# A change to a kernel

A Trainium2 kernel in raw Bass. Each change is traced through the code before it is run; then its result is given, and at the end why.

## The inputs

From the reference program:

~~~python
D_MODEL = 1024
BATCH = 1
SEQ = 512
DEPTH = 2
MIX_WIDTH = D_MODEL
A_HEADS = 4
A_HEAD_DIM = MIX_WIDTH // 2 // A_HEADS
A_WIDTH = A_HEADS * A_HEAD_DIM
B_HEADS = 4
B_HEAD_DIM = MIX_WIDTH // 2 // B_HEADS
B_WIDTH = B_HEADS * B_HEAD_DIM
IN_AB = A_WIDTH + 2 * B_WIDTH
CONV_WIDTH = 31
POOL_WINDOWS = (2, 4, 8, 16)
C_GROUPS = len(POOL_WINDOWS)
C_GROUP_DIM = D_MODEL // C_GROUPS
D_FF = int(math.ceil((8 * D_MODEL / 3) / 256) * 256)
N_EVEN = (DEPTH + 1) // 2
N_ODD = DEPTH // 2
RMS_EPS = 1e-6
LN_EPS = 1e-5
GRID_W = 64
CTX_LEN = 256
N_MIXERS = 2
BLOCK = 128
WINDOW = 128
HEAD_DIM = 64
A_HEADS_2 = D_MODEL // HEAD_DIM
A_KV_HEADS = max(1, A_HEADS_2 // 8)
B_HEADS_2 = D_MODEL // (2 * HEAD_DIM)
D_FF_2 = 4 * D_MODEL
N_MOD = 6
ROPE_BASE = 10000.0
SUBLN_EPS = 1e-5
NEG_INF = -1e30
DEEPNORM_ALPHA = (2 * DEPTH) ** 0.25
DEEPNORM_BETA = (8 * DEPTH) ** -0.25
N_A_LAYERS = (DEPTH + 1) // 2
N_B_LAYERS = DEPTH // 2
_drawn_inputs = setup_inputs
def setup_inputs(seed=0):
    out = dict(first_inputs(seed))
    for name, value in second_inputs(seed + 1).items():
        if name != "x":
            out[name + "_2"] = value
    return out
def setup_inputs(seed=0):
    import zlib
    import numpy as np
    out = dict(_drawn_inputs(seed))
    spreads = {}
    factors = {'conv_b': 3.7,
     'conv_ln_b': 7.282,
     'ctx_2': 3.409,
     'b_ada_2': 3.13,
     'a_wq_2': 5.403,
     'a_wk_2': 5.316,
     'a_sink_2': 8.0,
     'b_lq1_2': 64.0,
     'b_lk1_2': 64.0,
     'b_lq2_2': 8.0,
     'b_lk2_2': 64.0,
     'b_subln_g_2': 8.0}
    for name, (base, spread) in spreads.items():
        noise = np.random.default_rng([zlib.crc32(name.encode()), seed]).standard_normal(out[name].shape)
        drawn = base * np.exp(spread * noise) if base else spread * noise
        out[name] = __import__('jax').numpy.asarray(drawn.astype(out[name].dtype))
    for name, factor in factors.items():
        out[name] = (out[name] * factor).astype(out[name].dtype)
    return out
~~~

## The kernel

This version passes the check below. Parts that the changes do not touch are left out, as marked.

~~~python
import math
from contextlib import ExitStack
import numpy as np
import concourse.bass as bass
import concourse.mybir as mybir
F32 = mybir.dt.float32
F32R = mybir.dt.float32r
BF16 = mybir.dt.bfloat16
ALU = mybir.AluOpType
ACT = mybir.ActivationFunctionType
AX_X = mybir.AxisListType.X
P = 128
D = 1024
KT = D // P
T = 512
C = 256
TT = T + C
# ... lines 18 to 22 left out
DH = 64
# ... lines 24 to 41 left out
SCALE = DH ** -0.5
# ... lines 43 to 47 left out
Q_TILES = [*range(QT, NTT), *range(QT)]
UNITS = [(g, e, n, h) for g in range(2) for e in range(2) for n in Q_TILES for h in range(4)]
N_UNITS = len(UNITS)
LEAD = 3
# ... lines 52 to 61 left out
X_CTX = [(0, T), (T, C)]
# ... lines 63 to 79 left out
B_KV = B_FF[1] + FF_BLOCKS
B_WQA = B_KV + 2
# ... lines 82 to 100 left out
SPLITS = [0]
# ... lines 102 to 122 left out
def build(nc, ins, out):
    ctx = ExitStack()
    with ctx:
# ... lines 126 to 147 left out
        shared.update(pair0=("x0", 16), pair1=("x1", 16), pair_used=("sig", 4))
        shared.update(context=("csilu", 4), context_hi=("csm", 2), context_res=("pf", 4), context_out=("u", 4))
# ... lines 150 to 171 left out
        def sem(name):
            name = shared.get(name, (name, 0))[0]
            if name not in sems:
                sems[name] = ctx.enter_context(nc.semaphore(name))
            return sems[name]
        def when(name, count):
            return sem(name), count + shared.get(name, (name, 0))[1]
        def block_used(b):
            return when("w_used", 2 * b + 2)
        def z_ready(engine, bank):
            if bank in (4, 7):
                engine.wait_ge(*when("w_used", 2 * B_POOL + (1 if bank == 4 else 2)))
            else:
                engine.wait_ge(*when("map_done", 1 if bank in (0, 2, 6) else 2 if bank in (1, 3) else 3))
        X = sb("X", [P, KT, TT])
# ... lines 187 to 196 left out
        tmp = sb("tmp", [P, 4, TT])
# ... lines 198 to 222 left out
        sm = sb("sm", [P, 8, 8])
# ... lines 224 to 260 left out
        ending = nc.alloc_sbuf_tensor_at("ending", [P, 2, 4, 2 * P], F32R, offset=arena_at + 4 * HALVES_END)
        arow, at = carve(HALVES_END + 4 * T, 2, 256)
        band = nc.alloc_sbuf_tensor_at("band", [P, 4, BANDW], F32R, offset=arena_at + 4 * at)
        edge = nc.alloc_sbuf_tensor_at("edge", [P, 4, 2, EDGE], F32R, offset=arena_at + 4 * (at + 4 * BANDW))
        icnt, at = carve(at + 4 * BANDW + 8 * EDGE, 4, 2 * EDGE)
        assert at <= ARENA - KT * CSIL - ADA_GROUP - 2
        O, O_END = carve(0, KT, TT)
        cosq, at = carve(HALVES_END, T)
# ... lines 269 to 274 stand in the diff
        ptA0, at = carve(O_END, 5, T)
        assert at <= H_END
        kd, at = carve(base, 2, TT)
        vA, at = carve(at, NTT, P)
        q01 = nc.alloc_sbuf_tensor_at("q01", [P, 2, TT], F32R, offset=arena_at + 4 * H_END)
        q23 = nc.alloc_sbuf_tensor_at("q23", [P, 2, TT], F32R, offset=arena_at + 4 * at)
        assert at + 2 * TT <= ARENA
        ptA1 = nc.alloc_sbuf_tensor_at("ptA1", [P, 5, T], F32, offset=Ahi_at)
        ptA = [ptA0, ptA1]
        qs = [q23[:, 0, :], q23[:, 1, :], q01[:, 0, :], q01[:, 1, :], *(Ahi[:, 4 + h, :] for h in range(4))]
        swapB = tmp[:, 2:4, 0:T]
        probB = [tmp[:, 0, :], tmp[:, 2, :], std[:, :]]
        probB2 = [tmp[:, 1, :], tmp[:, 3, :]]
# ... lines 288 to 299 left out
        def square(h):
# ... lines 301 to 304 left out
            return tmp[:, h - EARLY, 0:T].rearrange("p (a n) -> p a n", a=2)
# ... lines 306 to 309 left out
        ps = ctx.enter_context(nc.psum_tensor("ps", [P, 8, 512], F32))
        psf = ps[:, :, :].rearrange("p b n -> p (b n)")
# ... lines 312 to 325 left out
        def k_turned(m):
            assert QK_BANKS[3 + 2 * m] == QK_BANKS[2 + 2 * m] + 1
            return psf[:, QK_BANKS[2 + 2 * m] * 512:QK_BANKS[2 + 2 * m] * 512 + TT]
        def norm_scale(name, c0, n):
            return psf[:, RSTD[name] * 512 + c0:RSTD[name] * 512 + c0 + n]
        def keys(n):
            return [*range(*window(n)), *range(QT, NTT)]
        def scores_at(u, n):
            mid = 2 * (u % 2) * 512 + 512
            return mid if len(keys(n)) == 4 else mid + C - len(keys(n)) * P
# ... lines 336 to 342 left out
        def _(sp):
# ... lines 344 to 371 left out
            for half in range(2):
                part = slice(half * HALF, (half + 1) * HALF)
                sp.wait_ge(*when("w_split", SPLITS[B_WOUT] + half + 1))
# ... lines 375 to 415 left out
        def _(pool):
            def split(s, half, loaded, nth):
                part = slice(half * HALF, (half + 1) * HALF)
                pool.wait_ge(*when(f"raw{s}{half}", loaded))
                pool.sem_inc(sem("w_turn"), 1)
                pool.tensor_scalar(whi[:, s, part], raw[:, s, part], 1.0, 1.0, ALU.mult, ALU.mult).then_inc(sem("w_hi"), 1)
                pool.wait_ge(*when("w_hi", nth))
                pool.tensor_tensor(wlo[:, s, part], raw[:, s, part], whi[:, s, part], ALU.subtract).then_inc(sem("w_split"), 1)
# ... lines 424 to 498 left out
            for half in range(2):
# ... lines 500 to 503 left out
                pool.wait_ge(*when("w_hi", SPLITS[b] + half + 1))
                pool.tensor_tensor(w9lo[:, part], w9[:, part], w9hi[:, part], ALU.subtract).then_inc(sem("w_split"), 1)
# ... lines 506 to 513 left out
            for u in range(N_UNITS):
                pool.wait_ge(*when("denA", u + 1))
                prob = probA[u % 4][:, 1:1 + len(keys(UNITS[u][2])) * P]
                pool.tensor_scalar(prob, prob, sm[:, u % 8, 2:3], 1.0, ALU.mult, ALU.mult).then_inc(sem("pA"), 1)
# ... lines 518 to 554 left out
        def _(pe):
            def product(dst, cols, b, off, rhs, k, kn):
                mm = None
                for w, part in ((whi, 0), (whi, 1), (wlo, 0)):
                    for c, (c0, n) in enumerate(cols):
                        mm = pe.matmul(dst[c], w[:, b % RING, off:off + P], rhs(k, part, c0, n),
                                       start=(k == 0 and w is whi and part == 0), stop=(k == kn - 1 and w is wlo))
                return mm
            def a_rhs(k, part, c0, n):
# ... lines 564 to 566 left out
            def columns(name, blocks, cols, dsts, ready=None):
                for k in range(KT):
                    if ready:
                        pe.wait_ge(*when(ready, k + 1))
                    for n, (ws, at) in enumerate(blocks):
                        if k % 4 == 0:
                            pe.wait_ge(*when("w_split", ws + (k // 4 + 1 if len(blocks) == 1 else k // 2 - n + 1)))
# ... lines 574 to 595 left out
            def norm_squares(name, cols):
                for k in range(KT):
                    pe.wait_ge(*when(f"{name}_sq", k + 1))
                    quarters(SQUARES[name], cols, tmp[:, k % 4, :], k).then_inc(sem(f"{name}_sum"), 1)
# ... lines 600 to 611 left out
            def dense(name, b0, cols, ready, first=0):
                slots = 8 // len(cols)
                dst = [[ps[:, (j % slots) * len(cols) + c, 0:n] for c, (_, n) in enumerate(cols)] for j in range(8)]
                blocks = [(SPLITS[b0 + i], b0 + i) for i in range(4)]
                for i in ((0, 2, 3) if ready else range(first, 4)):
                    both = bool(ready) and i == 0
                    if 2 * i + 2 > slots:
                        pe.wait_ge(*when(f"{name}_evac", 2 * i + 2 - slots))
                    columns(f"{name}_done", blocks[i:i + 1 + both], cols, dst[2 * i:], ready if both else None)
# ... lines 621 to 677 left out
            def wout(tiles, first, end):
                for j in tiles:
                    b = B_WOUT + j // 2
                    for k in range(first, end):
                        pe.wait_ge(*when("mix_out", k + 1))
                        if k % 4 == 0 or k == first:
                            pe.wait_ge(*when("w_split", SPLITS[b] + k // 4 + 1))
# ... lines 685 to 758 left out
            def down_job(name, i, ws, at, m, rhs, cols, slots):
                if m % 4 == 0:
                    pe.wait_ge(*when("w_split", ws + (m // 4 + 1)))
# ... lines 762 to 810 left out
            def pool_squares(k):
                pe.wait_ge(*when("n3_sq", k + 1))
                for t in range(QT):
                    mm = pe.matmul(ps[32 * t:32 * t + 32, 7, 0:P], ones[:, 0:32], tmp[:, k % 4, t * P:(t + 1) * P],
# ... lines 815 to 820 left out
            def pool_features(g, tiles):
                for t in tiles:
                    for k in range(2):
                        for a, w in ((Ahi, whi), (Alo, whi), (Ahi, wlo)):
                            at = g // 2 * HALF + k * 512 + g % 2 * 256
                            mm = pe.matmul(psf[:, t * D + g * 256:t * D + (g + 1) * 256], a[:, 2 * g + k, t * P:(t + 1) * P],
# ... lines 827 to 839 left out
            for g in range(4):
                for k in (2 * g, 2 * g + 1):
                    pool_squares(k)
                if g % 2 == 0:
                    pe.wait_ge(*when("w_split", SPLITS[B_POOL] + g // 2 + 1))
# ... lines 845 to 864 left out
            norm_squares("n4", X_ONLY)
            swiglu(1, "ff1", "n4_out")
            norm_squares("n5", X_ONLY)
            pe.wait_ge(*when("context_out", 1))
            columns("kvA_done", [(SPLITS[B_KV], B_KV)], X_CTX, [[ps[:, 4, :], ps[:, 5, 0:C]], [ps[:, 6, :], ps[:, 7, 0:C]]], "n5_out")
            pe.wait_ge(*when("w_split", SPLITS[B_KV + 2]))
            for k in range(KT):
# ... lines 872 to 886 stand in the diff
                mm = pe.transpose(psf[:, 4 * 512 + t * P:4 * 512 + (t + 1) * P], vT[:, t * P:(t + 1) * P], ident[:, :])
# ... lines 888 to 894 stand in the diff
                ends = [k for k in (ks[0], ks[-3]) if k != n] if n < QT else []
                high, low = kh[g], kl[g]
                pe.matmul(psf[:, at - 1:at], sink_rows[:, :], sink_parts[:, 8 * g + 4 * e + h:8 * g + 4 * e + h + 1], start=True,
                          stop=True, skip_group_check=True)
                cut = len(ks) * P - C
                def of_keys(part, first, last):
                    if len(ks) == 4:
                        k = part[:, 2 * P:TT] if n else part.rearrange("p (s c) -> p s c", c=C)[:, 0:3:2, :]
                        return pe.matmul(psf[:, at:at + 512], q, k, start=first, stop=last, skip_group_check=True)
                    mm = pe.matmul(psf[:, at + cut:at + cut + C], q, part[:, T:TT], start=first, stop=last, skip_group_check=True)
                    if n < QT:
                        mm = pe.matmul(psf[:, at:at + cut], q, part[:, ks[0] * P:ks[0] * P + cut], start=first, stop=last,
# ... lines 907 to 909 left out
                for k in ends:
                    a = at + (k - ks[0]) * P
                    pe.matmul(psf[:, a:a + P], maskb[:, 0, :], maskb[:, 1 if k < n else 2, :], start=False,
                              stop=False, skip_group_check=True)
                return of_keys(low, False, True)
            def turned(u, t):
                at = (4 + u % 2) * 512 + t * P if t < 4 else 7 * 512
                return psf[:, at:at + P]
            def window_turn(u):
                ks = keys(UNITS[u][2])
                pe.wait_ge(*when("pA", u + 1))
                pe.wait_ge(*when("ptA", u + 1))
                for t in range(len(ks)):
                    if t == 4:
                        pe.wait_ge(*when("ptA", u + 2))
                    mm = pe.transpose(turned(u, t), probA[u % 4][:, 1 + t * P:1 + (t + 1) * P], ident[:, :])
                mm.then_inc(sem("turnA"), 1)
            def window_values(four, part):
                g, _, n, _ = UNITS[4 * four]
                ks = keys(n)
                if part == 0:
                    pe.wait_ge(*when("ptA", 4 * four + 6))
                    pe.wait_ge(*when("oA", four + 1))
                for t in range(len(ks)):
                    if t // 2 == part:
                        heads = ptA[four % 2][:, t, :].rearrange("p (a h q) -> p h a q", a=2, h=2)
                        for h in range(2):
                            mm = pe.matmul(ps[DH * h:DH * h + DH, 6, 0:2 * P], vA[:, ks[t], DH * g:DH * g + DH], heads[:, h],
                                           start=(t == 0), stop=(t == len(ks) - 1), skip_group_check=True)
                        if t == len(ks) - 1:
                            mm.then_inc(sem("oA_done"), 1)
            pe.wait_ge(*when("maskb", 2))
            pe.wait_ge(*when("sink", 9))
# ... lines 943 to 948 stand in the diff
                        if e == 0 and h == 0:
                            pe.wait_ge(*when("ks", g + 1))
                        pe.wait_ge(*when("qs", 8 * g + 4 * e + h + 1))
                    pe.wait_ge(*when("sA_free", u + 1))
                    window_scores(u, g, e, n, h).then_inc(sem("sA"), 1)
                if LEAD <= u < N_UNITS + LEAD:
                    window_turn(u - LEAD)
                four, part = divmod(u - LEAD - 4, 4)
                if four >= 0 and part < 3:
                    window_values(four, part)
            dense("woA", B_WOA, X_CTX, "OA_split")
            pe.wait_ge(*when("woA_evac", 5))
            layernorm("l1", X_CTX, "woA_evac", 0)
            def mlp(l, name, cols, ready):
# ... lines 963 to 965 left out
                def up(i, at, more, ready=None):
                    columns(f"{name}_up", [(more + SPLITS[at], at)], cols, dsts, ready)
                def down(i, at, more, slot):
                    pe.wait_ge(*when(f"{name}_h", 2 * i + 2))
                    for m in range(KT):
                        down_job(name, i, more + SPLITS[at], at, m, h_rhs(slot), cols, slots)
# ... lines 972 to 981 left out
            mlp(0, "ml0", X_CTX, "l1_out")
            layernorm("l2", X_CTX, "ml0_dfree", 8 * ML_IT)
            def diff_turn(u, unit):
# ... lines 985 to 987 left out
                for t in range(NTT):
                    mm = pe.transpose(psf[:, turn_at(u) + t * P:turn_at(u) + (t + 1) * P], probB[u % 3][:, t * P:(t + 1) * P],
# ... lines 990 to 998 left out
            pe.sem_inc(sem("turnB"), 3)
            pe.sem_inc(sem("oB_done"), 1)
            def query_product(st, m):
                if m == 0:
                    pe.wait_ge(*when("sB_free", 16 * st + 2))
                    pe.wait_ge(*when("w_split", 6 * st + SPLITS[B_QKV + 1]))
                for k in range(KT):
                    if m == 0:
                        pe.wait_ge(*when("l2_out", k + 1))
                    mm = product([ps[:, QK_BANKS[m], :]], [(0, T)], B_QKV, k * 256 + m * P, a_rhs, k, KT)
                done(mm, "qkB_done", m == 1)
            def key_products(st):
                pe.wait_ge(*when("aT", 8 * st + 1))
                pe.wait_ge(*when("w_split", 6 * st + SPLITS[B_QKV + 2]))
# ... lines 1013 to 1021 left out
            def diff_step(st, last):
# ... lines 1023 to 1033 left out
                pe.wait_ge(*when("w_split", 6 * st + SPLITS[B_QKV + 3]))
# ... lines 1035 to 1099 left out
            for k in range(KT):
                pe.wait_ge(*when("OB_split", k + 1))
                for n in range(2):
                    if k % 4 == 0:
                        pe.wait_ge(*when("w_split", SPLITS[B_WOB + n] + k // 4 + 1))
# ... lines 1105 to 1129 left out
        def _(act):
            def copy(dst, src, scale=1.0):
                return act.activation(dst, src, ACT.Copy, scale=scale)
            def norm_squares(name, src, ready, before, each, width):
                act.preload_act_table(ACT.Sqrt)
                for k in range(KT):
# ... lines 1136 to 1141 left out
                    act.activation(tmp[:, k % 4, 0:width], src[:, k, 0:width], ACT.Square).then_inc(sem(f"{name}_sq"), 1)
            def norm_std(name, width, eps):
                act.wait_ge(*when(f"{name}_sum", KT))
                act.activation(roots[:, 0:width // 4], ps[:, SQUARES[name], 0:width // 4], ACT.Sqrt, scale=1.0 / D,
                               bias=epsr[:, eps:eps + 1]).then_inc(sem(f"{name}_std"), 1)
            def split_hi(name, src, ready, each, width):
                for k in range(KT):
                    act.wait_ge(*when(ready, each * (k + 1)))
                    copy(Ahi[:, k, 0:width], src(k)).then_inc(sem(f"{name}_hi"), 1)
# ... lines 1151 to 1157 left out
            def split_hi_modulated(name, use, cols):
                for nth, part in enumerate(PASSES[name]):
                    for k in range(KT):
                        act.wait_ge(*when(f"{name}_m", len(part) * (nth * KT + k + 1)))
                        for c in part:
                            c0, n = cols[c]
                            mm = act.activation(Ahi[:, k, c0:c0 + n], tmp[:, k % 4, c0:c0 + n], ACT.Identity,
                                                bias=s2[:, use, k, c:c + 1])
                        mm.then_inc(sem(f"{name}_hi"), 1)
            def layernorm(name, cols, use):
                width = sum(n for _, n in cols)
                act.wait_ge(*when(f"{name}_part", 1))
                copy(means[:, 0:width // 4], ps[:, PARTS[name], 0:width // 4]).then_inc(sem(f"{name}_parts"), 1)
# ... lines 1171 to 1175 left out
                for k in range(KT):
                    act.wait_ge(*when(f"{name}_y", k + 1))
                    act.activation(X[:, k, 0:width], X[:, k, 0:width], ACT.Identity,
                                   bias=v("ln2_b", KT + k)).then_inc(sem(f"{name}_res"), 1)
# ... lines 1180 to 1182 left out
            act.activation(lamt[:, 2:4], lamt[:, 0:2], ACT.Exp).then_inc(sem("lam"), 1)
            for t, j in enumerate((2, 3, 6, 7)):
# ... lines 1185 to 1188 left out
                act.activation(tmp[:, t, 0:T], ps[:, j, :], ACT.Sigmoid).then_inc(sem("sig"), 1)
            act.wait_ge(*when("csm_done", 1))
            for c in range(2):
                copy(csm[:, :, c * P:(c + 1) * P], ps[:, 4 + c, :].rearrange("p (h e) -> p h e", h=HEADS_A)).then_inc(sem("csm"), 1)
            for h in range(HEADS_A):
# ... lines 1194 to 1198 left out
                copy(pf[:, h, :], ps[:, PF_BANK[h], :]).then_inc(sem("pf"), 1)
            def fourier_mid(h):
# ... lines 1201 to 1204 left out
                copy(zz[:, h % 2, :], psf[:, zb:zb + 1024]).then_inc(sem("z"), 1)
            def fourier_out(h):
                act.wait_ge(*when("y_done", h + 1))
                copy(Ahi[:, h, 0:T], ps[:, h % 2, :]).then_inc(sem("mix_hi"), 1)
            def conv_squared(heads):
                for h in heads:
                    act.wait_ge(*when("cd", h + 1))
                    act.activation(tmp[:, h, 0:T], conv[:, h, :], ACT.Square).then_inc(sem("csq"), 1)
            def conv_roots(heads):
                for h in heads:
                    act.wait_ge(*when("cvar", h + 1))
                    act.activation(conv_root(h), ps[:, norm_bank(h), 0:P], ACT.Sqrt, scale=1.0 / P,
                                   bias=epsr[:, 1:2]).then_inc(sem("cstd"), 1)
            def conv_out(heads):
                for h in heads:
                    act.wait_ge(*when("cy", h + 1))
                    act.activation(tmp[:, h, 0:T], conv[:, h, :], ACT.Silu, bias=v("conv_ln_b", h)).then_inc(sem("csilu"), 1)
                for h in heads:
                    act.wait_ge(*when("csilu", h + 1))
                    copy(Ahi[:, 4 + h, 0:T], tmp[:, h, 0:T]).then_inc(sem("mix_hi"), 1)
# ... lines 1225 to 1240 left out
            def swiglu(f, name):
                B0 = B_FF[f]
                def rows(b_a):
                    for e in range(2):
# ... lines 1245 to 1248 left out
                        copy(arow[:, e, :], ps[:, 6 + e, 0:256]).then_inc(sem(f"{name}_arow"), 1)
                def step(i, b, slot, first, shared_rows=False):
                    for j in range(2):
# ... lines 1252 to 1257 left out
                        act.activation(tmp[:, 2 + j, 0:T], ps[:, j, :], ACT.Silu).then_inc(sem(f"{name}_silu"), 1)
                    if shared_rows:
                        act.wait_ge(*block_used(b + 3))
                        copy(arow[:, 0, :], ps[:, 6, 0:256]).then_inc(sem(f"{name}_arow"), 1)
                    for j in range(2):
                        act.wait_ge(*when(f"{name}_mul", 2 * i + j + 1))
                        copy(hhi[:, slot, j, 0:T], tmp[:, j, 0:T]).then_inc(sem(f"{name}_hi"), 1)
# ... lines 1265 to 1276 left out
            for k in range(KT):
                act.wait_ge(*when("ff0_dfree", 8 * FF_IT + k + 1))
                copy(Ahi[:, k, 0:T], X[:, k, 0:T], v("mix_g", KT + k)).then_inc(sem("n3_hi"), 1)
                if k >= 4:
                    act.wait_ge(*when("n3_sum", k - 3))
                act.activation(tmp[:, k % 4, 0:T], X[:, k, 0:T], ACT.Square).then_inc(sem("n3_sq"), 1)
            act.wait_ge(*when("n3_sum", KT))
            copy(std[:, 0:P], ps[:, 7, 0:P]).then_inc(sem("n3_row"), 1)
            act.wait_ge(*when("n3_col", 1))
            act.activation(sm[:, 0, 0:QT], ps[:, 7, 0:QT], ACT.Sqrt, scale=1.0 / D, bias=epsr[:, 0:1]).then_inc(sem("n3_std"), 1)
            act.wait_ge(*when("n3_rstd", 1))
            for bank in Z_TAKEN:
                z_ready(act, bank)
                copy(zhi[:, bank // 2, bank % 2 * 512:bank % 2 * 512 + 512], ps[:, bank, :],
                     sm[:, 1, bank // 2:bank // 2 + 1]).then_inc(sem("z_hi"), 1)
# ... lines 1292 to 1297 left out
            for k in range(KT):
                act.activation(context[:, k, T:TT], X[:, k, T:TT], ACT.Identity, scale=s1[:, 0, k, 1:2],
                               bias=s2[:, 0, k, 1:2]).then_inc(sem("context"), 1)
            act.wait_ge(*when("context", KT))
            copy(Ahi[:, :, T:TT], context[:, :, T:TT]).then_inc(sem("context_hi"), 1)
            copy(X[:, :, T:TT], X[:, :, T:TT], ALPHA).then_inc(sem("context_res"), 1)
            rms("n5", "ff1_dfree", 8 * FF_IT, split=False)
            split_hi_modulated("n5", 0, X_ONLY)
            def swap_halves(swap, slot, src, scale):
                for q in range(4):
                    mm = copy(swap[32 * q:32 * q + 32, slot, :], src[32 * (q ^ 1):32 * (q ^ 1) + 32, :], scale)
                return mm
            act.preload_act_table(ACT.Exp)
            act.wait_ge(*when("tables", 16 * 4))
            copy(maskb[:, 0, :], ident[:, :]).then_inc(sem("maskb"), 1)
            copy(maskb[:, 1:3, :], masks).then_inc(sem("maskb"), 1)
            for j in range(2):
# ... lines 1315 to 1318 left out
                bank = 4 + 2 * j
                copy(kd[:, j, T:TT], ps[:, bank + 1, 0:C])
                swap_halves(swapA, j, ps[:, bank, :], 1.0).then_inc(sem("kvA_swap"), 1)
            act.wait_ge(*block_used(B_KV + 1))
            copy(vT[:, 0:T], ps[:, 2, :])
            copy(vT[:, T:TT], ps[:, 3, 0:C]).then_inc(sem("kvA_evac"), 1)
            def take_keys(g):
                act.wait_ge(*when("kvA_evac", 2))
                copy(kh[g], kd[:, g, :]).then_inc(sem("ks_hi"), 1)
# ... lines 1328 to 1355 stand in the diff
                four = (4 + u % 2) * 512
                act.wait_ge(*when("turnA", u + 5))
                act.wait_ge(*when("oA_done", u // 4 + 1))
                if nk > 4:
                    copy(ptA[u // 4 % 2][:, 4, h * P:(h + 1) * P], psf[:, 7 * 512:7 * 512 + P])
                    nk = 4
                copy(ptA[u // 4 % 2][:, 0:nk, h * P:(h + 1) * P],
                     psf[:, four:four + nk * P].rearrange("p (t q) -> p t q", t=nk)).then_inc(sem("ptA"), 1)
            for u in range(N_UNITS + LEAD):
# ... lines 1365 to 1378 stand in the diff
                        take_keys(1)
            for k in range(KT):
                if k == 0:
                    act.wait_ge(*when("oA", 25))
                copy(Ahi[:, k, :], O[:, k, :]).then_inc(sem("OA_hi"), 1)
            layernorm("l1", X_CTX, 1)
            def mlp(l, name, cols):
                B0 = B_ML[l]
                width = sum(n for _, n in cols)
                def step(i, b_u, slot, first):
                    for j in range(2):
# ... lines 1390 to 1395 left out
                        for c, (c0, n) in enumerate(cols):
                            mm = act.activation(tmp[:, 2 + j, c0:c0 + n], ps[:, j * len(cols) + c, 0:n], ACT.Relu)
                        mm.then_inc(sem(f"{name}_relu"), 1)
                    for j in range(2):
                        act.wait_ge(*when(f"{name}_mul", 2 * i + j + 1))
                        copy(hhi[:, slot, j, 0:width], tmp[:, j, 0:width]).then_inc(sem(f"{name}_hi"), 1)
# ... lines 1402 to 1405 left out
            act.sem_inc(sem("aT"), 1)
            act.sem_inc(sem("vB"), 2)
            act.sem_inc(sem("sB_free"), 2)
            mlp(0, "ml0", X_CTX)
            layernorm("l2", X_CTX, 2)
            def heads_row(nth):
                act.wait_ge(*when("oB_ms", nth))
                copy(std[:, 0:P], ps[:, 8 - nth, 0:P]).then_inc(sem("oB_row"), 1)
            def diff_step(st, last):
                b = 3 * st + B_QKV
                def swapped(src, scale, nth):
                    act.wait_ge(*when("qkB", 4 * st + nth + 1))
                    swap_halves(swapB, nth % 2, src, scale).then_inc(sem("swB"), 1)
                def query_hi(m):
                    act.wait_ge(*when("qkB", 4 * st + m + 3))
                    for t in range(2):
                        q_two = q_turned(m)[DH * t:DH * t + DH].rearrange("p (a n) -> p a n", a=2)
                        for half in range(2):
                            mm = copy(qB[m][DH * half:DH * half + DH, 2 * t:2 * t + 2, :], q_two)
                    mm.then_inc(sem("qkB_hi"), 1)
                def key_hi(m):
# ... lines 1427 to 1431 left out
                    for t in range(2):
                        mm = copy(kB[m][t][DH * t:DH * t + DH], k_turned(m)[DH * t:DH * t + DH])
# ... lines 1434 to 1447 left out
                def take_heads_values(t):
# ... lines 1449 to 1452 left out
                    copy(vB[:, t, :], ps[:, 6 + t % 2, 0:256]).then_inc(sem("vB"), 1)
                for t in range(V_FIRST):
                    take_heads_values(t)
                for u in range(10):
                    if u < 8:
                        act.wait_ge(*when("turnB", 8 * st + u + (2 if u < 2 else 1)))
                        for t in range(2):
# ... lines 1460 to 1462 left out
                            act.activation((probB2[u % 2] if t else probB[u % 3]), psf[:, a:a + TT], ACT.Exp, bias=c[:, t:t + 1],
                                           accum_out=c[:, 2 + t:3 + t]).then_inc(sem("sB_free"), 1)
# ... lines 1465 to 1470 left out
                    for v_u in TURNED_B[u]:
# ... lines 1472 to 1474 left out
                        copy(aT[:, :, n * P:(n + 1) * P],
                             psf[:, turn_at(v_u):turn_at(v_u) + TT].rearrange("p (t q) -> p t q", t=NTT)).then_inc(sem("aT"), 1)
# ... lines 1477 to 1479 left out
            def heads_root(early):
                act.wait_ge(*when("oB_flag", 1 if early else 2))
                part = hnorm[:, 1, head_columns(early)]
                act.activation(part, part, ACT.Sqrt, scale=1.0 / P, bias=epsr[:, 2:3]).then_inc(sem("oB_std"), 1)
            def head_hi(h):
                act.wait_ge(*when("oB_n", h + 1))
                copy(Ahi[:, h, 0:T], O[:, h, 0:T]).then_inc(sem("OB_hi"), 1)
# ... lines 1487 to 1489 left out
            for n in range(2):
                act.wait_ge(*when("oB_t", n + 1))
                act.activation(tmp[:, n, 0:T], tmp[:, n, 0:T], ACT.Square).then_inc(sem("oB_sq"), 1)
# ... lines 1493 to 1502 left out
        def _(dve):
# ... lines 1504 to 1513 left out
            def rms(name, g):
                norm_rstd(name, T)
                for k in range(KT + 1):
                    if k < KT:
                        scaled(name, k, g, tmp[:, k % 4, 0:T]).then_inc(sem(f"{name}_y"), 1)
# ... lines 1519 to 1572 left out
            dve.tensor_reduce(lamt[:, 0:2], products, AX_X, ALU.add).then_inc(sem("lam"), 1)
# ... lines 1574 to 1659 left out
            dve.tensor_reduce(sel[:, :], ident[:, :].rearrange("p (g c) -> p c g", g=P // ADA_GROUP)[:, 0:2 * ADA_SHARED, :],
                              AX_X, ALU.add).then_inc(sem("sel"), 1)
# ... lines 1662 to 1667 left out
            def swiglu(f, name):
                B0 = B_FF[f]
                dve.sem_inc(sem(f"{name}_dfree"), 8)
# ... lines 1671 to 1699 left out
                def hidden(i, b_u, j, first=False):
# ... lines 1701 to 1707 left out
                    dve.tensor_tensor(tmp[:, j, 0:T], ps[:, 2 + j, :], tmp[:, 2 + j, 0:T], ALU.mult).then_inc(sem(f"{name}_mul"), 1)
# ... lines 1709 to 1757 left out
            dve.reciprocal(sm[:, 1, 0:QT], sm[:, 0, 0:QT]).then_inc(sem("n3_rstd"), 1)
            dve.wait_ge(*when("n3_rstd", 1))
            for n, bank in enumerate(Z_TAKEN):
                at = bank % 2 * 512
                dve.wait_ge(*when("z_hi", n + 1))
                dve.scalar_tensor_tensor(out=zlo[:, bank // 2, at:at + 512], in0=ps[:, bank, :], scalar=sm[:, 1, bank // 2:bank // 2 + 1],
                                         in1=zhi[:, bank // 2, at:at + 512], op0=ALU.mult, op1=ALU.subtract).then_inc(sem("z_lo"), 1)
# ... lines 1765 to 1778 left out
            def modulations(layer):
# ... lines 1780 to 1783 left out
                for n, (gain, bias) in enumerate(gains):
# ... lines 1785 to 1788 left out
                    if bias:
                        dve.tensor_scalar(rb[:, use, :], v(*bias, KT), ALPHA, None, ALU.mult).then_inc(sem("mods"), 1)
# ... lines 1791 to 1794 left out
                for n, (gain, bias) in enumerate(gains):
                    for src in range(2 if bias else 0):
                        use = 2 * layer + n
                        dve.tensor_tensor(s2[:, use, :, src], s1[:, use, :, src], v(*bias, KT), ALU.mult).then_inc(sem("mods"), 1)
                        done += 1
                dve.wait_ge(*when("mods", done))
                for n, (gain, bias) in enumerate(gains):
                    use, shift = 2 * layer + n, 3 * n
                    if bias:
# ... lines 1804 to 1806 left out
                    for src in range(2 if bias else 1):
# ... lines 1808 to 1823 left out
            for k in range(KT):
                dve.scalar_tensor_tensor(out=X[:, k, 0:T], in0=X[:, k, 0:T], scalar=rg[:, 0, k:k + 1], in1=norm_scale("n5", 0, T),
                                         op0=ALU.mult, op1=ALU.mult).then_inc(sem("n5_res"), 1)
            def rotate(dst, src, scale, half, plain_sem, rot_sem, out_sem):
                dve.scalar_tensor_tensor(out=dst, in0=src, scalar=scale, in1=cosq, op0=ALU.mult,
                                         op1=ALU.mult).then_inc(sem(plain_sem[0]), 1)
                dve.tensor_tensor(half, half, sinq, ALU.mult).then_inc(sem(rot_sem[0]), 1)
                dve.wait_ge(*when(plain_sem[0], plain_sem[1]))
                dve.wait_ge(*when(rot_sem[0], rot_sem[1]))
                dve.tensor_tensor(dst, dst, half, ALU.add).then_inc(sem(out_sem), 1)
            def move(dst, src):
                return dve.tensor_scalar(dst, src, 1.0, None, ALU.mult)
            for j in range(2):
                dve.wait_ge(*when("kvA_swap", j + 1))
                rotate(kd[:, j, 0:T], ps[:, 4 + 2 * j, :], 1.0, swapA[:, j, :], ("kvA_cos", j + 1), ("kvA_sin", j + 1), "kvA_evac")
            dve.wait_ge(*when("vA_done", 1))
            dve.tensor_copy(vA.rearrange("p t d -> p (t d)"), psf[:, 4 * 512:4 * 512 + TT]).then_inc(sem("vA"), 1)
            def take_keys(g):
                dve.wait_ge(*when("ks_hi", g + 1))
                dve.tensor_tensor(kl[g], kd[:, g, :], kh[g], ALU.subtract).then_inc(sem("ks"), 1)
            def take_query(g, e, h):
                half = slice(DH * (h % 2), DH * (h % 2) + DH)
                other = slice(DH - DH * (h % 2), 2 * DH - DH * (h % 2))
# ... lines 1847 to 1861 stand in the diff
            dve.sem_inc(sem("oA"), 1)
            def take_values(four):
                g, e, n, _ = UNITS[4 * four]
                dve.wait_ge(*when("oA_done", four + 3))
                move(O[:, 4 * g + 2 * e:4 * g + 2 * e + 2, n * P:(n + 1) * P],
# ... lines 1867 to 1877 stand in the diff
                        take_keys(1)
                if 1 <= u < N_UNITS + 1:
                    c = sm[:, (u - 1) % 8, :]
                    dve.wait_ge(*when("sA_free", u + 2))
                    dve.reciprocal(c[:, 2:3], c[:, 1:2]).then_inc(sem("denA"), 1)
                four, part = divmod(u - LEAD - 7, 4)
                if four >= 0 and part == 0:
                    take_values(four)
            for k in range(KT):
                split_lo("OA_split", "OA_hi", k, O[:, k, :], TT)
            dve.wait_ge(*when("n5_res", KT))
            dve.wait_ge(*when("context_res", 1))
            for j in range(8):
# ... lines 1891 to 1894 left out
                for c, (c0, n) in enumerate(X_CTX):
# ... lines 1896 to 1900 left out
            layernorm("l1", X_CTX, 1)
            def mlp(l, name, cols):
                B0 = B_ML[l]
                width = sum(n for _, n in cols)
                dve.sem_inc(sem(f"{name}_dfree"), 8)
                def hidden(i, j, first=False):
# ... lines 1907 to 1909 left out
                    r = tmp[:, 2 + j, 0:width]
                    dve.tensor_tensor(tmp[:, j, 0:width], r, r, ALU.mult).then_inc(sem(f"{name}_mul"), 1)
                def hidden_lo(i, slot, j):
                    dve.wait_ge(*when(f"{name}_hi", 2 * i + j + 1))
                    dve.tensor_tensor(hlo[:, slot, j, 0:width], tmp[:, j, 0:width], hhi[:, slot, j, 0:width],
# ... lines 1915 to 1951 left out
            dve.sem_inc(sem("qkB"), 2)
            dve.sem_inc(sem("oB"), 1)
            mlp(0, "ml0", X_CTX)
            layernorm("l2", X_CTX, 2)
            def diff_step(st, last):
# ... lines 1957 to 1998 left out
                def take_values(hh):
                    head = 2 * st + hh
                    dve.wait_ge(*when("oB_done", head + 2))
                    move(O[:, bass.ds(head, 1), 0:T].rearrange("p a t -> p (a t)"), ps[:, 6, :]).then_inc(sem("oB"), 1)
                for u in range(9):
                    if u >= 1:
                        divisors(u - 1)
                    if u < 8:
                        for t in range(2):
                            a = 2 * t * 512 + P
                            dve.wait_ge(*when("sB", 16 * st + 2 * u + t + 1))
                            dve.tensor_reduce(sm[:, u % 4, t:t + 1], psf[:, a:a + TT], AX_X, ALU.max,
                                              negate=True).then_inc(sem("nmB"), 1)
# ... lines 2012 to 2040 left out
            def head_small(n):
                dve.wait_ge(*when("oB", 8 + n))
                dve.wait_ge(*when("turnB", 8 * 3 + 6 + 4))
                dve.tensor_scalar(tmp[:, n, 0:T], O[:, EARLY + n, 0:T], SUB_SCALE, SUB_CLAMP, ALU.mult, ALU.min).then_inc(sem("oB_small"), 1)
                dve.wait_ge(*when("oB_small", n + 1))
                dve.tensor_scalar(tmp[:, n, 0:T], tmp[:, n, 0:T], -SUB_CLAMP, None, ALU.max).then_inc(sem("oB_t"), 1)
# ... lines 2047 to 2087 left out
    both = np.stack([np.cos(ang), -np.sin(ang)])
# ... lines 2089 to 2169 left out
~~~

## The check

Each version is built for the chip and then run in the instruction-level simulator with its race detector on. The run must end, and the outputs must be finite and agree with the reference within bounds. A version can fail by a data race, a semaphore race, a deadlock, NaN or inf, wrong values, a read of memory that it has not written, or a refusal by the build. The simulator fills memory that was never written with NaN and refuses most reads of bytes that still belong to an earlier tile.

## Change 1, to the kernel above

~~~diff
--- before.py
+++ after.py
@@ -269,6 +269,7 @@
         sinq, at = carve(at, T)
         masks, base = carve(at, 2, P)
         swapA = halves[:, :, 0:T]
+        swapQ = [tmp[:, 3, 0:T], tmp[:, 0, 0:T]]
         vT = tmp[:, 1, :]
         kh, kl = (std_r[:, :], Alo[:, 0, :]), (rstd_r[:, :], Alo[:, 1, :])
         probA = [tmp[:, i, 0:641] for i in (2, 3, 0, 1)]
@@ -872,15 +873,18 @@
                 mm = product([ps[:, 2, :], ps[:, 3, 0:C]], X_CTX, B_KV + 1, k * 256, a_rhs, k, KT)
             mm.then_inc(sem("w_used"), 2)
             def query_tile(j):
+                b = B_WQA + j // 2
+                if j >= 4:
+                    pe.wait_ge(*when("qA_evac", j - 3))
+                bank = 2 * (j % 4)
                 for k in range(KT):
-                    if j == 0 and k % 4 == 0:
-                        pe.wait_ge(*when("w_split", SPLITS[B_WQA] + k // 4 + 1))
-                    mm = product([ps[:, 2 * j, :], ps[:, 2 * j + 1, 0:C]], X_CTX, B_WQA, k * 256 + j * P, a_rhs, k, KT)
-                    if j == 1 and k % 4 == 3:
+                    if j % 2 == 0 and k % 4 == 0:
+                        pe.wait_ge(*when("w_split", SPLITS[b] + k // 4 + 1))
+                    mm = product([ps[:, bank, :], ps[:, bank + 1, 0:C]], X_CTX, b, k * 256 + j % 2 * P, a_rhs, k, KT)
+                    if j % 2 and k % 4 == 3:
                         mm.then_inc(sem("w_used"), 1)
-                if j == 0:
+                if j % 2 == 0:
                     mm.then_inc(sem("qA_done"), 1)
-            pe.wait_ge(*when("n5_res", KT))
             query_tile(0)
             pe.wait_ge(*when("kvA_evac", 3))
             for t in range(NTT):
@@ -888,7 +892,8 @@
             mm.then_inc(sem("vA_done"), 1)
             query_tile(1)
             pe.wait_ge(*when("vA", 1))
-            dense("qA", B_WQA, X_CTX, None, 1)
+            for j in range(2, 8):
+                query_tile(j)
             def window_scores(u, g, e, n, h):
                 q = qs[4 * e + h][:, n * P:(n + 1) * P]
                 at, ks = scores_at(u, n), keys(n)
@@ -943,6 +948,10 @@
             pe.sem_inc(sem("turnA"), 4)
             pe.sem_inc(sem("oA_done"), 2)
             for u in range(N_UNITS + LEAD + 3):
+                if u == 0:
+                    pe.wait_ge(*when("qA_evac", 6))
+                if u == LEAD:
+                    pe.wait_ge(*when("qA_evac", 8))
                 if u < N_UNITS:
                     g, e, n, h = UNITS[u]
                     if n == Q_TILES[0]:
@@ -1328,28 +1337,37 @@
             def take_query(g, e, h):
                 half = slice(DH * (h % 2), DH * (h % 2) + DH)
                 copy(qs[4 * e + h][half], O[half, 4 * g + 2 * e + h // 2, :]).then_inc(sem("qs_hi"), 1)
+            act.sem_inc(sem("ptA"), 2)
+            act.sem_inc(sem("sA_free"), 2)
+            def unit_exp(u):
+                n = UNITS[u][2]
+                W = len(keys(n)) * P
+                a = scores_at(u, n) - 1
+                c = sm[:, u % 8, :]
+                act.wait_ge(*when("nmA", u + 1))
+                act.wait_ge(*when("turnA", u + 1))
+                act.activation(probA[u % 4][:, 0:W + 1], psf[:, a:a + W + 1], ACT.Exp, bias=c[:, 0:1],
+                               accum_out=c[:, 1:2]).then_inc(sem("sA_free"), 1)
             for j in range(8):
+                if j == 7:
+                    unit_exp(0)
                 if j % 2:
                     act.wait_ge(*block_used(B_WQA + j // 2))
                 else:
                     act.wait_ge(*when("qA_done", j // 2 + 1))
                 bank = 2 * (j % 4)
                 copy(O[:, j, T:TT], ps[:, bank + 1, 0:C], SCALE)
-                if j < 2:
-                    act.wait_ge(*when("kvA_evac", 3))
-                else:
+                if j >= 2:
                     act.wait_ge(*when("qA_evac", j - 1))
-                swap_halves(swapA, j % 2, ps[:, bank, :], SCALE).then_inc(sem("qA_swap"), 1)
+                for q in range(4):
+                    mm = copy(swapQ[j % 2][32 * q:32 * q + 32], ps[32 * (q ^ 1):32 * (q ^ 1) + 32, bank, :], SCALE)
+                mm.then_inc(sem("qA_swap"), 1)
                 if j == 1:
                     take_keys(0)
-                    act.wait_ge(*when("qA_evac", 1))
-                    for h in range(2):
+                if j in (1, 2):
+                    act.wait_ge(*when("qA_evac", j))
+                    for h in (2 * j - 2, 2 * j - 1):
                         take_query(0, 0, h)
-            act.wait_ge(*when("qA_evac", 8))
-            for h in (2, 3):
-                take_query(0, 0, h)
-            act.sem_inc(sem("ptA"), 2)
-            act.sem_inc(sem("sA_free"), 2)
             def take_turned(u):
                 n, h = UNITS[u][2:]
                 nk = len(keys(n))
@@ -1365,14 +1383,8 @@
                 if u >= LEAD:
                     take_turned(u - LEAD)
                 if u < N_UNITS:
-                    n = UNITS[u][2]
-                    W = len(keys(n)) * P
-                    a = scores_at(u, n) - 1
-                    c = sm[:, u % 8, :]
-                    act.wait_ge(*when("nmA", u + 1))
-                    act.wait_ge(*when("turnA", u + 1))
-                    act.activation(probA[u % 4][:, 0:W + 1], psf[:, a:a + W + 1], ACT.Exp, bias=c[:, 0:1],
-                                   accum_out=c[:, 1:2]).then_inc(sem("sA_free"), 1)
+                    if u:
+                        unit_exp(u)
                     if u in TAKE_AT:
                         take_query(*TAKE_AT[u])
                     if u == KEYS_AT:
@@ -1847,15 +1859,22 @@
                 dve.wait_ge(*when("qs_hi", 8 * g + (4 * e + h + 1)))
                 dve.tensor_tensor(qs[4 * e + h][other], O[half, 4 * g + 2 * e + h // 2, :], qs[4 * e + h][half],
                                    ALU.subtract).then_inc(sem("qs"), 1)
+            def unit_max(u):
+                n = UNITS[u][2]
+                W = len(keys(n)) * P
+                a = scores_at(u, n) - 1
+                dve.wait_ge(*when("sA", u + 1))
+                dve.tensor_reduce(sm[:, u % 8, 0:1], psf[:, a:a + W + 1], AX_X, ALU.max, negate=True).then_inc(sem("nmA"), 1)
             for j in range(8):
+                if j == 7:
+                    unit_max(0)
                 dve.wait_ge(*when("qA_swap", j + 1))
-                rotate(O[:, j, 0:T], ps[:, 2 * (j % 4), :], SCALE, swapA[:, j % 2, :], ("qA_cos", j + 1), ("qA_sin", j + 1), "qA_evac")
+                rotate(O[:, j, 0:T], ps[:, 2 * (j % 4), :], SCALE, swapQ[j % 2], ("qA_cos", j + 1), ("qA_sin", j + 1), "qA_evac")
                 if j == 1:
                     take_keys(0)
-                    for h in range(2):
+                if j in (1, 2):
+                    for h in (2 * j - 2, 2 * j - 1):
                         take_query(0, 0, h)
-            for h in (2, 3):
-                take_query(0, 0, h)
             dve.wait_ge(*when("vA", 1))
             dve.wait_ge(*when("kvA_evac", 3))
             dve.wait_ge(*when("qA_evac", 8))
@@ -1867,11 +1886,8 @@
                      ps[:, 6, 0:2 * P].rearrange("p (a q) -> p a q", a=2)).then_inc(sem("oA"), 1)
             for u in range(N_UNITS + LEAD + 4):
                 if u < N_UNITS:
-                    n = UNITS[u][2]
-                    W = len(keys(n)) * P
-                    a = scores_at(u, n) - 1
-                    dve.wait_ge(*when("sA", u + 1))
-                    dve.tensor_reduce(sm[:, u % 8, 0:1], psf[:, a:a + W + 1], AX_X, ALU.max, negate=True).then_inc(sem("nmA"), 1)
+                    if u:
+                        unit_max(u)
                     if u in TAKE_AT:
                         take_query(*TAKE_AT[u])
                     if u == KEYS_AT:
~~~

### Trace

**Step 1. The diff, hunk by hunk.**
- Hunk 1 adds `swapQ = [tmp[:, 3, 0:T], tmp[:, 0, 0:T]]`.
- Hunk 2 (PE) generalises `query_tile` to any j, with `bank = 2 * (j % 4)`, and waits on `qA_evac` for j >= 4. It also deletes `pe.wait_ge(*when("n5_res", KT))`.
- Hunk 3 (PE) replaces `dense("qA", ...)` with `query_tile(2..7)`.
- Hunk 4 (PE) adds waits `qA_evac` 6 at u = 0 and 8 at u = 3.
- Hunk 5 (ACT) defines `unit_exp`, runs unit 0 before j = 7, moves the initial `ptA` and `sA_free` increments up, drops the `kvA_evac` 3 wait, writes `swapQ`, and takes queries 2 and 3 at j = 2.
- Hunk 6 (ACT) guards `unit_exp(u)` with `if u`.
- Hunks 7 and 8 (DVE) do the same with `unit_max`, and `rotate` reads `swapQ`.

**Step 2. Is tmp free for swapQ?**
Slots 3 and 0 carried n5 data. ACT first writes slot 3 after `qA_done` 1. PE reaches that after its `n5_out` waits up to KT, so the split inputs are finished. Slot 1 holds `vT` and is not touched. For j = 2, slot 3 is rewritten after `qA_evac` 1; for j = 7, slot 0 is rewritten after `qA_evac` 6, the rotate of j = 5. Each reuse is closed by `act.wait_ge(*when("qA_evac", j - 1))`.

**Step 3. Do the probabilities collide with swapQ?**
`probA` order is slots 2, 3, 0, 1. Unit 0 writes slot 2 while DVE may still rotate j = 6 from slot 3: disjoint. Unit 1 writes slot 3 after `nmA` 2, which DVE raises after all rotates. Unit 2 (slot 0) needs `nmA` 3. These are ordered.

**Step 4. Early queries.**
At j = 2 ACT waits `qA_evac` 2, then copies O[:, 1] into `qs[2]` and `qs[3]`, the `q01` tile at `H_END`. Whether `halves` lies there is in left-out lines. If it does, its last reader is the kv rotate on DVE, which precedes `qA_evac` 2, and the query swaps no longer use it. `qs[0]` and `qs[1]` keep their place at j = 1. DVE's subtraction waits for `qs_hi`. The context columns of O were copied by ACT before the swap that DVE waited on, so `qA_evac` covers them too.

**Step 5. Keys after the dropped `kvA_evac` 3 wait.**
`take_keys(0)` waits `kvA_evac` 2, which the ACT increment plus one DVE increment could meet. Is that ambiguous? At j = 1 ACT has already passed `block_used(B_WQA)`, raised by `query_tile(1)`, and PE issued that tile after `pe.wait_ge(*when("kvA_evac", 3))`. All three increments have arrived. `kh[0]` and `kl[0]` are `std_r` and `rstd_r`, not the Alo rows the remaining products read.

**Step 6. PSUM for tiles 1 to 7.**
Tile 1 uses banks 2,3 after `kvA_evac` 3, which covers ACT's `vT` copy. Tile 2 uses 4,5 after `vA` 1. Tile 3 uses 6,7, read by the kv evacuation and covered by 3. Tile 4 uses 0,1 after `qA_evac` 1; tile 7 uses 6,7 after 4. ACT's read of bank+1 precedes the swap increment DVE waits on. Weight counts: j odd increments at k = 3 and k = 7, two per block, matching `2 * b + 2`; j = 0, 2, 4, 6 raise `qA_done` 1 to 4.

**Step 7. Can j = 7 deadlock?**
ACT needs `nmA` 1, DVE needs `sA` 1, and PE needs `qA_evac` 6, `ks` 1, `qs` 1 and `sA_free` 1. Rotates 0 to 5 need only swaps 0 to 5. `sA_free` starts at 2 before the j loop, and `turnA` gets 4 before the unit loop. Unit 0 writes columns from 511, in banks 0 and 1, where tile 4 was evacuated. Unit 1 uses banks 2,3, covered by 6. Unit 2 needs `sA_free` 3 from `unit_exp(0)` and `qs` 3 from j = 2. At u = 3 PE waits 8, reachable once ACT and DVE pass unit 0, before `window_turn(0)` touches bank 4. The producers of `sink` 9 are left out; no printed line of the moved region raises it. No cycle shows.

**Step 8. What did the deleted `n5_res` wait protect?**
DVE runs, for every k, `in1=norm_scale("n5", 0, T)` and increments `n5_res`. `norm_scale` reads `psf` at `RSTD[name] * 512`, a full PSUM bank. PE does not read X here, so the wait guarded that bank from `query_tile(0)`, whose k = 0 product writes banks 0 and 1.

Which bank is RSTD["n5"]? The table is left out. The preceding PE work writes 4, 5, 6, 7 (`kvA_done` columns) and 2, 3 (the `vT` product) with no printed wait on `n5_res`. For the passing version to be clean, that leaves banks 0 and 1, the ones newly unguarded, barring a hidden edge.

**Step 9. Does another edge replace it?**
Among PE's waits before its first write are `context_out` 1, `n5_out`, `w_split` at `SPLITS[B_KV + 2]` and `w_split` for B_WQA.
- `n5_out` covers the normalised activations that the products consume, not the later residual multiply. It cannot include `n5_res`.
- `w_split` appears in printed lines as a Pool increment that depends on raw weights and `w_hi`. No printed Pool wait involves `n5_res`.
- `context_out` has its producer left out. On DVE, nothing printed between the residual loop and the kv rotates raises it.
- `kvA_evac` 3 would order it, since DVE rotates after the residuals, but PE waits for that only after `query_tile(0)`.
- `dve.wait_ge(*when("n5_res", KT))` later is on DVE and far downstream.

So the eight DVE reads for k = 0..7 and the first PE writes of banks 0 and 1 are unordered in the printed code. The engines run separate streams. The Trainium skill's PSUM page says a TensorE write and a VectorE access in one bank and quadrant at once collide, and asks for semaphore guarding by bank.

**Step 10. Remaining legality.**
ACT copies from 32-partition PSUM slices to SBUF, DVE reads one PSUM operand with SBUF partners, and all start partitions of a `rotate` are 0. Nothing is allocated anew.

**Step 11. Weighing.**
The buffer moves, early queries and early unit 0 all close. The open item is the removed `n5_res` wait: `query_tile(0)` can overwrite the n5 scale bank while DVE still multiplies X by it. The race detector should report it before any value check. The remaining doubt is the left-out bank table and a possible hidden edge through the weight splits. The forecast is a data race in PSUM.

Verdict before the run: it fails with a data race (chance of passing: 24 in 100).

### Result

The version failed with a data race.

~~~text
PsumBankConflict: PSUM bank conflict (core 0): PE WRITE(ps) and the earlier DVE READ(ps) both use PSUM bank 1, partitions 0-31, and nothing orders them: the earlier instruction is DVE instruction #1154 and engine PE is only synchronized with DVE instructions through #1146.
Prior Instruction I-15261 : DVE TensorScalarPtr out=[dt.float32@X_set+5376:[[6144, 128], [1, 512]]] in=[dt.float32@X_set+5376:[[6144, 128], [1, 512]], dt.float32@rg_set+7:[[32, 128], [1, 1]], dt.float32@ps_set+512:[[4096, 128], [1, 512]]] op0=AluOpType.mult reverse0=False op1=AluOpType.mult reverse1=False apply_transpose=False is_tensor_scalar_addr=False is_scalar_tensor_tensor=True is_tensor_tensor_scan=False negate_second_output=False  update:S[res]++1
Current Instruction I-5576 :  PE Matmult out=[dt.float32@ps_set+512:[[4096, 128], [1, 256]]] in=[dt.float32r@Ahi_set+512:[[6144, 128], [1, 256]], dt.float32r@whi_set:[[6144, 128], [1, 128]]] start_tensor_calc=True stop_tensor_calc=False tile_size=(128, 128) tile_position=(0, 0) 
~~~

## Trying a fix

Step 8 found it. The DVE read is the k = 7 residual multiply (`X_set+5376` is 7 * 768, `rg_set+7`); `ps_set+512` is bank 1, which `query_tile(0)` writes at k = 0. The deleted PE wait on `n5_res` has to return before that tile.

~~~diff
--- before.py
+++ after.py
@@ -886,4 +886,5 @@
                 if j % 2 == 0:
                     mm.then_inc(sem("qA_done"), 1)
+            pe.wait_ge(*when("n5_res", KT))
             query_tile(0)
             pe.wait_ge(*when("kvA_evac", 3))
~~~

All eight reads of the scale bank now finish before the first query product. DVE reaches them ahead of the kv rotates and needs nothing from the query tiles, and the passing version held the same wait here, so no cycle or count should arise. The risk is a fault that this one hid, in the early unit 0, `swapQ` or the early queries, where left-out lines decide the overlaps; the printed edges for these close. Chance of passing: 87 in 100.

The patched version passed the check.

The pass confirms that the wait for all eight `n5_res` increments orders the residual multiplies before the first query product; the patched version was not run on a chip. It cures the fault. It gives up only the overlap of `query_tile(0)` with those multiplies, and keeps the early unit 0, `swapQ` and the early queries. No run tested any of those hunks alone.

## Why change 1 failed

The rule that decides the case is in the Trainium skill's PSUM page: accesses by two engines to one PSUM bank and quadrant need a semaphore between them. Before the change, the PE wait on `n5_res` gave that order. On a chip (not run), an overlap there raises `PSUM_COLLISION` with wrong reads, and even without overlap an early PE write replaces scales that DVE still needs for X.

The trace in hindsight. The forecast was right, and by the real cause. Steps 8 and 9 decided it, and they hold: the deleted wait guarded the n5 scale bank, and no printed wait before `query_tile(0)` replaces it.

Step 8 narrowed the bank to "banks 0 and 1" by elimination, since the `RSTD` table is left out; the message settles it as bank 1. Step 9 left a hidden edge through `context_out` or `w_split` possible; the message rules it out. Step 7's "columns from 511" rests on the left-out `window`, and the producers of `sink` 9 are not printed. Step 3 says that DVE may still rotate j = 6 while unit 0 writes slot 2. In fact DVE runs that rotate before `unit_max(0)`, whose `nmA` 1 ACT awaits, so the rotate is over by then; the step's conclusion stands. The patched version keeps the early unit 0, the `swapQ` slots and the early queries, so its pass supports steps 2 to 7 in the simulator.

To carry over. When a change deletes a semaphore wait ahead of a matmul, list every PSUM bank that the following products write and find the last read or write of each by every other engine, including a normalisation scale read as an elementwise operand. Then check that another wait placed before the first write to that bank, not after it, covers those accesses.
